# A change to a kernel

A Trainium2 kernel in Tile for eight cores. Each change is traced through the code before it is run; then its result is given, and at the end why.

## The inputs

From the reference program:

~~~python
D_MODEL = 2048
BATCH = 1
SEQ = 256
DEPTH = 2
RET_HEAD_DIM = 256
RET_HEADS = (D_MODEL // 2) // RET_HEAD_DIM
RET_WIDTH = RET_HEADS * RET_HEAD_DIM
RET_CHUNK = 128
POOL_WINDOWS = (2, 4, 8, 16)
POOL_WIDTH = D_MODEL - RET_WIDTH
POOL_GROUP = POOL_WIDTH // len(POOL_WINDOWS)
EVEN_IN = 4 * RET_WIDTH + POOL_WIDTH
ATTN_HEAD_DIM = 64
ATTN_Q_HEADS = D_MODEL // ATTN_HEAD_DIM
ATTN_KV_HEADS = ATTN_Q_HEADS // 8
ATTN_GROUP = ATTN_Q_HEADS // ATTN_KV_HEADS
ATTN_Q_WIDTH = ATTN_Q_HEADS * ATTN_HEAD_DIM
ATTN_KV_WIDTH = ATTN_KV_HEADS * ATTN_HEAD_DIM
ODD_IN = ATTN_Q_WIDTH + 2 * ATTN_KV_WIDTH
WINDOW = 128
ATTN_BLOCK = 128
D_FF = 5632
CONV_WIDTH = 3
N_EVEN = (DEPTH + 1) // 2
N_ODD = DEPTH // 2
DEEPNORM_ALPHA = (2 * DEPTH) ** 0.25
DEEPNORM_BETA = (8 * DEPTH) ** -0.25
LN_EPS = 1e-5
kernel_name = 'hybrid_retention_pool_swa_sink_convffn'
_drawn_inputs = setup_float32
def setup_float32(seed: int = 0) -> dict:
    key = jax.random.key(0)
    ks = jax.random.split(key, 16)
    def nrm(k, shape, scale):
        return jax.random.normal(k, shape, jnp.float32) * scale
    return {
        'x': nrm(ks[0], (BATCH, SEQ, D_MODEL), 1.0),
        'ln_gain': 1.0 + nrm(ks[1], (DEPTH, 2, D_MODEL), 0.02),
        'ln_bias': nrm(ks[2], (DEPTH, 2, D_MODEL), 0.02),
        'even_w_in': nrm(ks[3], (N_EVEN, D_MODEL, EVEN_IN), D_MODEL ** -0.5),
        'pool_w': nrm(ks[4], (N_EVEN, len(POOL_WINDOWS), POOL_GROUP, POOL_GROUP), POOL_GROUP ** -0.5),
        'pool_scale': 1.0 + nrm(ks[5], (N_EVEN, POOL_WIDTH), 0.1),
        'even_w_out': nrm(ks[6], (N_EVEN, D_MODEL, D_MODEL), DEEPNORM_BETA * D_MODEL ** -0.5),
        'attn_w_qkv': nrm(ks[7], (N_ODD, D_MODEL, ODD_IN), D_MODEL ** -0.5),
        'attn_b_qkv': nrm(ks[8], (N_ODD, ODD_IN), 0.02),
        'attn_sinks': nrm(ks[9], (N_ODD, ATTN_Q_HEADS), 0.5),
        'attn_w_out': nrm(ks[10], (N_ODD, ATTN_Q_WIDTH, D_MODEL), DEEPNORM_BETA * ATTN_Q_WIDTH ** -0.5),
        'ffn_w_in': nrm(ks[11], (DEPTH, D_MODEL, 2 * D_FF), D_MODEL ** -0.5),
        'ffn_conv_w': nrm(ks[12], (DEPTH, CONV_WIDTH, 2 * D_FF), CONV_WIDTH ** -0.5),
        'ffn_conv_b': nrm(ks[13], (DEPTH, 2 * D_FF), 0.02),
        'ffn_w_out': nrm(ks[14], (DEPTH, D_FF, D_MODEL), DEEPNORM_BETA * D_FF ** -0.5),
    }
def setup_float32(seed=0):
    import zlib
    import numpy as np
    out = dict(_drawn_inputs(seed))
    spreads = {}
    factors = {'attn_b_qkv': 8.0, 'attn_sinks': 5.103, 'ffn_conv_b': 6.075}
    for name, (base, spread) in spreads.items():
        noise = np.random.default_rng([zlib.crc32(name.encode()), seed]).standard_normal(out[name].shape)
        drawn = base * np.exp(spread * noise) if base else spread * noise
        out[name] = jnp.asarray(drawn.astype(out[name].dtype))
    for name, factor in factors.items():
        out[name] = (out[name] * factor).astype(out[name].dtype)
    return out
def setup_inputs():
    return {k: jnp.asarray(v).astype(jnp.bfloat16) for k, v in setup_float32(0).items()}
~~~

## The kernel

This version passes the check below.

~~~python
import math
import numpy as np
import ml_dtypes
import concourse.bass as bass
from concourse import mybir
from concourse.libnrt import (
    TRN2_NUM_CORES_PER_NODE,
    PhysicalAddress,
    get_dma_mask_from_physical,
    logical_to_physical_core_id,
)
from concourse.kernels.custom_comms.operand import DstId, remote_transfer
BF = mybir.dt.bfloat16
F32 = mybir.dt.float32
ALU = mybir.AluOpType
AF = mybir.ActivationFunctionType
AX = mybir.AxisListType
D = 2048
S = 256
KB = D // 128
ALPHA = float((2 * 2) ** 0.25)
EPS = 1e-5
FF = 5632
FC = FF // 8
NCH = 2
N = S // NCH
NG = N + 2
IN_FLIGHT = 1100 * 1024
ALLC = ("core_a", "core_b", "hbm")
PAIR = ("core_a", "core_b")
def input_shard_spec():
    return {
        "even_w_in": (None, "hbm", None),
        "pool_w": (None, PAIR, None, "hbm"),
        "pool_scale": (None, ALLC),
        "attn_sinks": (None, ALLC),
        "attn_w_out": (None, ALLC, None),
        "ffn_w_out": (None, ALLC, None),
    }
def _tables():
    j = np.arange(128)[:, None].astype(np.float64)
    i = np.arange(128)[None, :].astype(np.float64)
    dec = np.zeros((4, 128, 256))
    pool = np.zeros((4, 128, 384))
    for h in range(4):
        lg = math.log1p(-(2.0 ** (-5.0 - h)))
        sc = 256.0 ** -0.5
        dec[h, :, :128] = np.where(i >= j, np.exp(lg * np.maximum(i - j, 0)), 0.0) * sc
        dec[h, :, 128:] = np.exp(lg * (128 + i - j)) * sc
        w = (2, 4, 8, 16)[h]
        t = np.arange(256)[None, :]
        s = np.arange(256)[:, None]
        p = ((s <= t) & (s > t - w)) / np.minimum(t + 1, w) - (s == t)
        pool[h, :, :256] = p[:128]
        pool[h, :, 256:] = p[128:, 128:]
    slopes = (2.0 ** (-8.0 / 32)) ** np.arange(1, 33)
    slo = np.broadcast_to(slopes.reshape(8, 1, 4), (8, 128, 4)).astype(np.float32)
    hi = slo.astype(ml_dtypes.bfloat16).astype(np.float32)
    slo = np.concatenate([hi, slo - hi], axis=2)
    qi = np.arange(128)[:, None]
    kj = np.arange(256)[None, :]
    delta = 128 + qi - kj
    nd = np.where((delta >= 0) & (delta < 128), -delta, -1e30)
    return (
        dec.astype(np.float32),
        pool.astype(ml_dtypes.bfloat16),
        np.ascontiguousarray(slo).astype(np.float32),
        nd.astype(ml_dtypes.bfloat16),
        np.eye(128).astype(ml_dtypes.bfloat16),
    )
def _pair_plan():
    plans = []
    for slot in (0, 1):
        phys = [logical_to_physical_core_id(lg, slot, trn_type="TRN2") for lg in range(TRN2_NUM_CORES_PER_NODE)]
        to = {}
        for lg, ps in enumerate(phys):
            pd = phys[lg ^ 1]
            to[ps] = (pd, get_dma_mask_from_physical(ps, pd))
        plans.append(to)
    return plans
def kernel(tc, ins, outs):
    nc = tc.nc
    out = outs[0]
    G = [list(range(8))]
    dec_np, pool_np, slo_np, nd_np, id_np = _tables()
    dec_d = nc.inline_tensor(dec_np, name="dec_t")
    pool_d = nc.inline_tensor(pool_np, name="pool_t")
    slo_d = nc.inline_tensor(slo_np, name="slo_t")
    nd_d = nc.inline_tensor(nd_np, name="nd_t")
    id_d = nc.inline_tensor(id_np, name="id_t")
    blk_np = np.kron(np.eye(16), np.full((8, 8), 1.0 / 8)).astype(np.float32)
    blk_d = nc.inline_tensor(blk_np, name="blk_t")
    ET = mybir.EngineType
    with (
        tc.sbuf_pool(name="const", bufs=1) as cp,
        tc.sbuf_pool(name="win", bufs=4) as wip,
        tc.sbuf_pool(name="win1", bufs=2) as wip1,
        tc.sbuf_pool(name="win2", bufs=2) as wip2,
        tc.sbuf_pool(name="wout", bufs=8) as wop,
        tc.sbuf_pool(name="act", bufs=1) as ap_,
        tc.sbuf_pool(name="tmp", bufs=2) as tp,
        tc.sbuf_pool(name="tmp1", bufs=1) as tp1,
        tc.sbuf_pool(name="tmp3", bufs=3) as tp3,
        tc.psum_pool(name="ps", bufs=5) as pp,
        tc.psum_pool(name="ps2", bufs=2) as pp2,
        tc.psum_pool(name="ps3", bufs=1) as pp3,
    ):
        flight = []
        def wait_for(d, name, reason):
            tc.add_manual_dep(d.ins, name,
                              mybir.DependencyInfo(mybir.DependencyClass.Sync, mybir.DependencyReason.DATA), reason=reason)
        def ld(out, in_, limit=IN_FLIGHT):
            d = nc.sync.dma_start(out=out, in_=in_)
            size = 2 * math.prod(out.shape)
            left = limit - size
            for prev, n in reversed(flight):
                if left < n:
                    wait_for(d, prev, "few loads in flight")
                    break
                left -= n
            flight.append((d.ins.name, size))
            return d
        queue = []
        def later(out, in_):
            queue.append((out, in_))
        def pump(size=None, after=None, limit=IN_FLIGHT):
            while queue and (size is None or size > 0):
                o, i = queue.pop(0)
                d = ld(o, i, limit)
                if after is not None:
                    wait_for(d, after.ins.name, "behind an exchange")
                    after = None
                if size is not None:
                    size -= 2 * math.prod(o.shape)
        ident = cp.tile([128, 128], BF, name="ident")
        ld(out=ident[:], in_=id_d[:, :])
        pid = nc.sync.partition_id()
        pair = pid // 2
        half = pid % 2
        krows = lambda a: a.rearrange("(k p) c -> p k c", p=128)
        xin_t = wop.tile([128, D], BF, name="wout")
        xin = [xin_t[:, c * 1024:(c + 1) * 1024] for c in range(NCH)]
        for c in range(NCH):
            ld(out=xin[c], in_=ins["x"][0, c * N:(c + 1) * N, bass.ds(half * 1024, 1024)])
        ewin = ins["even_w_in"]
        win0 = []
        for g, ks in enumerate(((0, 2, 4), (4, 8))):
            t = wip1.tile([128, 8192], BF, name="win1") if g == 0 else wip2.tile([128, 7168], BF, name="win2")
            tv = t[:, 0:5120].rearrange("p (k c) -> p k c", k=4)
            for k, e in zip(ks, ks[1:]):
                rows = slice(k * 128, e * 128)
                for b in range(5):
                    ld(out=tv[:, k - 4 * g:e - 4 * g, b * 256:(b + 1) * 256],
                       in_=krows(ewin[0, rows, bass.ds(b * 1024 + pair * 256, 256)]))
            win0 += [tv[:, k, :] for k in range(4)]
        dec = cp.tile([128, 256], F32, name="dec")
        ld(out=dec[:], in_=dec_d[bass.ds(pair, 1), :, :].rearrange("o p f -> (o p) f"))
        pmat = cp.tile([128, 384], BF, name="pmat")
        ld(out=pmat[:], in_=pool_d[bass.ds(pair, 1), :, :].rearrange("o p f -> (o p) f"))
        pw = cp.tile([128, 2, 128], BF, name="pw")
        ld(out=pw[:], in_=krows(ins["pool_w"][0, 0, :, :]))
        psc_b = cp.tile([128, 1], BF, name="psc_b")
        ld(out=psc_b[:], in_=ins["pool_scale"][0, :].rearrange("(p b) -> p b", b=1))
        ewo = ins["even_w_out"]
        wout0 = []
        for k in range(2):
            t = wop.tile([128, D], BF, name="wout")
            later(out=t[:], in_=ewo[0, bass.ds(k * 1024 + pid * 128, 128), :])
            wout0.append(t[:])
        snd_t = ap_.tile([128, NCH, 8, 2 * N], BF, name="snd")
        snd = [snd_t[:, c] for c in range(NCH)]
        PW = 1280
        snd_f = snd_t[:].rearrange("p c r f -> p (c r f)")
        psnd = snd_f[:, 0:2 * PW].rearrange("p (c f) -> p c f", c=2)
        xo_in = snd_f[:, 2 * PW:2 * PW + NCH * 256].rearrange("p (c f) -> p c f", c=NCH)
        later(out=xo_in, in_=ins["x"][0, :, bass.ds(pid * 256, 256)].rearrange("(c p) f -> p c f", p=N))
        slo = cp.tile([128, 8], F32, name="slo")
        later(out=slo[:], in_=slo_d[bass.ds(pid, 1), :, :].rearrange("o p f -> (o p) f"))
        nd = cp.tile([128, 256], BF, name="nd")
        later(out=nd[:], in_=nd_d[:, :])
        lnr = tp1.tile([128, 4, 2 * N], BF, name="a1")[0:4, 0:2, :]
        for gi, nm in enumerate(("ln_gain", "ln_bias")):
            ld(out=lnr[:, gi, :], in_=ins[nm][:, :, bass.ds(pid * 256, 256)].rearrange("l s f -> (l s) f"))
        def load_conv(l):
            t = cp.tile([8, FC], BF, name=f"cwr{l}")
            for b in range(2):
                later(out=t[b * 4:b * 4 + 3, :], in_=ins["ffn_conv_w"][l, :, bass.ds(b * FF + pid * FC, FC)])
                later(out=t[b * 4 + 3:b * 4 + 4, :], in_=ins["ffn_conv_b"][l:l + 1, bass.ds(b * FF + pid * FC, FC)])
            return t
        def load_ffn_in(l):
            fw = ins["ffn_w_in"]
            cwr = load_conv(l)
            win = []
            for g, (c0, n, kk) in enumerate(((0, 256, 4), (256, 448, 2))):
                if g == 0:
                    ts = [wip.tile([128, 4096], BF, name="win") for b in range(2)]
                else:
                    ts = [wip1.tile([128, 8192], BF, name="win1"), wip2.tile([128, 7168], BF, name="win2")]
                tv = [t[:].rearrange("p (k c) -> p k c", k=KB) for t in ts]
                for b in range(2):
                    for k in range(0, KB, kk):
                        later(out=tv[b][:, k:k + kk, 0:n],
                              in_=krows(fw[l, k * 128:(k + kk) * 128, bass.ds(b * FF + pid * FC + c0, n)]))
                win.append(tv)
            return win, cwr
        def load_ffn_out(l):
            wo = []
            for k in range(6):
                n = 128 if k < 5 else 64
                t = wop.tile([128, D], BF, name="wout")
                for h in range(2):
                    later(out=t[0:n, h * 1024:(h + 1) * 1024],
                       in_=ins["ffn_w_out"][l, k * 128:k * 128 + n, h * 1024:(h + 1) * 1024])
                wo.append(t[:])
            return wo
        ffn0 = load_ffn_in(0)
        wo0 = load_ffn_out(0)
        n_ffn0 = len(queue)
        wq = cp.tile([128, KB, 384], BF, name="wq")
        qw = ins["attn_w_qkv"]
        for k in range(0, KB, 4):
            later(out=wq[:, k:k + 4, 0:256], in_=krows(qw[0, k * 128:(k + 4) * 128, bass.ds(pid * 256, 256)]))
            later(out=wq[:, k:k + 4, 256:320], in_=krows(qw[0, k * 128:(k + 4) * 128, bass.ds(2048 + pair * 64, 64)]))
            later(out=wq[:, k:k + 4, 320:384], in_=krows(qw[0, k * 128:(k + 4) * 128, bass.ds(2304 + pair * 64, 64)]))
        bq = cp.tile([128, 3], BF, name="bq")
        bqi = ins["attn_b_qkv"]
        later(out=bq[:, 0:2], in_=bqi[0, bass.ds(pid * 256, 256)].rearrange("(b p) -> p b", p=128))
        for hh in range(2):
            later(out=bq[hh * 64:hh * 64 + 64, 2:3],
               in_=bqi[0, bass.ds(2048 + hh * 256 + pair * 64, 64)].rearrange("(p i) -> p i", i=1))
        snk_b = cp.tile([128, 4], BF, name="snk_b")
        later(out=snk_b[:], in_=ins["attn_sinks"][0:1, :].broadcast_to((128, 4)))
        wao = []
        for k in range(2):
            t = wop.tile([128, D], BF, name="wout")
            later(out=t[:], in_=ins["attn_w_out"][0, k * 128:(k + 1) * 128, :])
            wao.append(t[:])
        sg = [ap_.tile([128, 256], BF, name=f"sg{c}") for c in range(NCH)]
        ones = cp.tile([128, 128], BF, name="ones")
        identf = cp.tile([128, 128], F32, name="identf")
        nhalf = cp.tile([128, 1], F32, name="nhalf")
        lng_b = cp.tile([128, 2, 4, 2], BF, name="lng_b")
        lng = cp.tile([128, 2, 4, 2], F32, name="lng")
        lnga = cp.tile([128, 2, 2], F32, name="lnga")
        psc = cp.tile([128, 1], F32, name="psc")
        nsnk = cp.tile([128, 4], F32, name="nsnk")
        diag = cp.tile([128, 8, 128], BF, name="diag")
        bqf = cp.tile([128, 3], F32, name="bqf")
        snk = cp.tile([128, 4], F32, name="snk")
        cwf = cp.tile([128, 4, 11], F32, name="cwf")
        dummy = cp.tile([128, 1], F32, name="dummy")
        rs = [ap_.tile([128, 8, 2 * N], BF, name=f"rs{c}") for c in range(NCH)]
        ag = [ap_.tile([128, 8, 2, NG], BF, name=f"ag{c}") for c in range(NCH)]
        zs = [ap_.tile([128, 2, NG], BF, name=f"zs{c}") for c in range(NCH)]
        RM = [ap_.tile([128, 2, N], F32, name=f"RM{c}") for c in range(NCH)]
        base = [ap_.tile([128, N], BF, name=f"base{c}") for c in range(NCH)]
        corr = ap_.tile([128, 12, N], BF, name="corr")
        halo = ap_.tile([128, 6, 2, 2], BF, name="halo")
        sr = [ap_.tile([128, 8, 2], F32, name=f"sr{c}") for c in range(NCH)]
        prcv = [ap_.tile([128, PW], BF, name=f"prcv{c}") for c in range(NCH)]
        xo = [ap_.tile([128, 2, N], BF, name=f"xo{c}") for c in range(NCH)]
        xt = [prcv[c][:, 0:256].rearrange("p (m f) -> p m f", m=8) for c in range(NCH)]
        Pt = [prcv[c][:, 256:1280].rearrange("p (h k) -> p h k", h=4) for c in range(NCH)]
        mm = nc.tensor.matmul
        pst = pp3.tile([128, 512], F32, name="pst")
        def warm(n):
            for _ in range(2 * n):
                mm(pst[:, 384:512], ones[:], ones[:], start=True, stop=True)
        def acc():
            return pp.tile([128, 512], F32, name="acc")
        def table(func):
            nc.scalar.activation(dummy[:], nhalf[:], func)
        with (
            tc.collective(
                replica_groups=G,
                shared_outs=[t[:] for t in rs] + [t[:] for t in ag] + [t[:] for t in sr] + [t[:] for t in prcv],
                sems=4 * NCH * 3 + NCH,
            ) as cc,
            tc.manual_schedule(engines={ET.PE, ET.DVE, ET.Activation, ET.Pool}),
        ):
            sems = list(cc.sems)
            nc.vector.memset(ones[:], 1.0)
            warm(18)
            nc.vector.memset(nhalf[:], -0.5)
            for c in range(NCH):
                nc.gpsimd.memset(base[c][:], 0.0)
            nc.gpsimd.memset(corr[:], 0.0)
            table(AF.Silu)
            nc.gpsimd.tensor_copy(identf[:], ident[:])
            def xk(c, kb):
                return ag[c][:, kb // 2, kb % 2, :]
            xT = [ag[c][:].rearrange("p r b n -> p (r b) n")[:, :, 0:N] for c in range(NCH)]
            for c in range(NCH):
                for g4 in range(2):
                    pt = pp2.tile([128, 4, N], BF, name="tr")
                    for q in range(4):
                        kb = g4 * 4 + q
                        nc.tensor.transpose(pt[:, q, :], xin[c][:, kb * 128:(kb + 1) * 128], ident[:])
                    eng = nc.vector.tensor_copy if g4 % 2 == 0 else nc.scalar.copy
                    eng(xT[c][:, g4 * 4:g4 * 4 + 4, :], pt[:])
                    warm(4)
            pt = pp2.tile([128, 4, N], BF, name="tr")
            for gi in range(2):
                for b in range(2):
                    nc.tensor.transpose(pt[:, gi * 2 + b, 0:4], lnr[:, gi, b * 128:(b + 1) * 128], ident[0:4, 0:4])
            nc.vector.tensor_copy(lng_b[:], pt[:, :, 0:4].rearrange("p (g b) l -> p g l b", g=2))
            nc.gpsimd.tensor_copy(lng[:], lng_b[:])
            nc.gpsimd.tensor_scalar(lnga[:], lng[:, :, 2, :], ALPHA, None, ALU.mult)
            pqk = [acc() for _ in range(NCH)]
            pvg = [acc() for _ in range(NCH)]
            pu = acc()
            for k in range(KB // 2):
                for c in range(NCH):
                    for m in range(4):
                        mm(pqk[c][:, m * N:(m + 1) * N], win0[k][:, m * 128:(m + 1) * 128], xT[c][:, k, :],
                           start=(k == 0 and m == 0), stop=(k == KB // 2 - 1), skip_group_check=True)
                    mm(pvg[c][:], xT[c][:, k, :], win0[k][:, 512:1024], start=(k == 0), stop=(k == KB // 2 - 1))
                    mm(pu[:, c * 256:(c + 1) * 256], xT[c][:, k, :], win0[k][:, 1024:1280],
                       start=(k == 0 and c == 0), stop=(k == KB // 2 - 1), skip_group_check=True)
            ffn1 = load_ffn_in(1)
            warm(24)
            pump(800 * 1024)
            hs, last = [], {}
            for c in range(NCH):
                nc.scalar.copy(psnd[:, c, 0:512], pqk[c][:])
                nc.vector.tensor_copy(psnd[:, c, 512:1024], pvg[c][:])
                last["p2p"] = nc.scalar.copy(psnd[:, c, 1024:1280], pu[:, c * 256:(c + 1) * 256])
            pump(2200 * 1024, after=last["p2p"])
            plans = _pair_plan()
            for c in range(NCH):
                psem = sems[4 * NCH * 3 + c]
                for arm in tc.SwitchCoreId(
                    [ET.Pool], n=TRN2_NUM_CORES_PER_NODE if plans[0] == plans[1] else 4 * TRN2_NUM_CORES_PER_NODE
                ):
                    pd, mask = plans[arm.node_id_4 & 1][arm.pa.phys]
                    pa_ = PhysicalAddress.from_phys(pd)
                    cc.remote_dma_fused([remote_transfer(
                        dst_ids=[DstId(rid=pa_.rid, pnc=pa_.pnc)], dma_engine_mask=mask,
                        remote_sem=psem.sem, src=psnd[:, c, :], dst=prcv[c][:])])
                cc.wait_inc(psem, 16, acquire=[prcv[c][:]])
            for c in range(NCH):
                h = prcv[c]
                nc.vector.tensor_add(h[:], psnd[:, c, :], h[:])
                hs.append(h)
            for c in range(NCH):
                nc.scalar.activation(sg[c][:], hs[c][:, 768:1024], AF.Silu)
            table(AF.Gelu)
            nc.gpsimd.tensor_copy(psc[:], psc_b[:])
            own = nc.tensor.partition_id()
            own = (own % 2) * 128
            def residual_in(c):
                pt = pp2.tile([128, 4, N], BF, name="tr")
                for b in range(2):
                    nc.tensor.transpose(pt[:, b, :], xo_in[:, c, b * 128:(b + 1) * 128], ident[:])
                nc.vector.tensor_copy(xo[c][:], pt[:, 0:2, :])
            def out_proj(c, ys, ws, by_token=False):
                po = [acc() for _ in range(4)]
                first = len(ys) - 2
                def part(g4, lo, hi):
                    for q in range(4):
                        m = ((g4 // 2) * 4 + q) * 2 + g4 % 2 if by_token else g4 * 4 + q
                        for i in range(lo, hi):
                            mm(po[g4][:, q * N:(q + 1) * N], ws[i][:, m * 128:(m + 1) * 128], ys[i],
                               start=(i == 0 and q == 0), stop=(i == len(ys) - 1), skip_group_check=True)
                if first:
                    for g4 in range(4):
                        part(g4, 0, first)
                for g4 in range(4):
                    part(g4, first, len(ys))
                    eng = nc.vector.tensor_copy if g4 % 2 == 0 else nc.scalar.copy
                    if by_token:
                        m8 = (g4 // 2) * 4
                        to = snd[c].rearrange("p s (b t m) -> p s b t m", b=2, t=16)[:, :, g4 % 2, :, m8:m8 + 4]
                        eng(to, po[g4][:].rearrange("p (q s t) -> p s t q", q=4, s=8))
                    else:
                        last["out"] = eng(snd[c][:, 2 * g4:2 * g4 + 2, :].rearrange("p a b -> p (a b)"), po[g4][:])
                    yield
            def exchange_ln(si, c, pe_sum):
                s0, s1, s2 = sems[(si * NCH + c) * 3:(si * NCH + c) * 3 + 3]
                inc = cc.remote_dma_broadcast_einops(rs[c][:], snd[c][:], remote_sem=s0,
                                                     rearrange="R p S f -> S p R f")
                cc.wait_inc(s0, inc, acquire=[rs[c][:]])
                nc.gpsimd.tensor_copy(zs[c][:, :, N:NG].rearrange("p b g -> p g b"), lng_b[:, :, si, :])
                yield
                if pe_sum:
                    pz = acc()
                    for r in range(8):
                        mm(pz[:, 0:2 * N], ident[:], rs[c][:, r, :], start=(r == 0), stop=(r == 7))
                    total = pz[:, 0:2 * N]
                else:
                    a1 = tp1.tile([128, 4, 2 * N], BF, name="a1")
                    nc.vector.tensor_add(a1[:], rs[c][:, 0:4, :], rs[c][:, 4:8, :])
                    a2 = tp1.tile([128, 2, 2 * N], BF, name="a2")
                    nc.vector.tensor_add(a2[:], a1[:, 0:2, :], a1[:, 2:4, :])
                    a3 = tp.tile([128, 2 * N], BF, name="a3")
                    nc.vector.tensor_add(a3[:], a2[:, 0, :], a2[:, 1, :])
                    total = a3[:]
                z = tp.tile([128, 2, N], BF, name="z")
                nc.vector.scalar_tensor_tensor(z[:].rearrange("p a b -> p (a b)"),
                                               xo[c][:].rearrange("p a b -> p (a b)"), ALPHA, total,
                                               ALU.mult, ALU.add)
                nc.scalar.mul(zs[c][:, 0, 0:N], z[:, 0, :], lng[:, 0, si, 0:1])
                last["z"] = nc.vector.tensor_scalar(zs[c][:, 1, 0:N], z[:, 1, :], lng[:, 0, si, 1:2], None, ALU.mult)
                inc = cc.remote_dma_broadcast_einops(
                    ag[c][:].rearrange("p r b n -> p r (b n)"), zs[c][:].rearrange("p b n -> p (b n)"),
                    remote_sem=s2, repeat="R p f -> S p R f")
                cc.wait_inc(s2, inc, acquire=[ag[c][:]])
                zq = tp.tile([128, 2, N], BF, name="zq")
                nc.scalar.activation(zq[:], z[:], AF.Square)
                yield
                for j, src in enumerate((z, zq)):
                    for b in range(2):
                        mm(pst[:, j:j + 1], src[:, b, :], ones[:, 0:1], start=(b == 0), stop=(b == 1))
                row = tp.tile([128, 2], F32, name="row")
                nc.scalar.mul(row[:], pst[:, 0:2], 1.0 / D)
                inc = cc.remote_dma_broadcast_einops(sr[c][:], row[:], remote_sem=s1, repeat="R p f -> S p R f")
                cc.wait_inc(s1, inc, acquire=[sr[c][:]])
                yield
                sm = tp.tile([128, 2], F32, name="sm")
                nc.vector.tensor_reduce(sm[:], sr[c][:].rearrange("p r f -> p f r"), AX.X, ALU.add)
                nv = tp.tile([128, 1], F32, name="nv")
                nc.vector.scalar_tensor_tensor(nv[:], sm[:, 0:1], sm[:, 0:1], sm[:, 1:2], ALU.mult, ALU.subtract)
                ve = tp.tile([128, 1], F32, name="ve")
                nc.vector.tensor_scalar(ve[:], nv[:], -1.0, EPS, ALU.mult, ALU.add)
                rm = tp.tile([128, 4], F32, name="rm")
                nc.gpsimd.tensor_tensor(rm[:, 0:1], ve[:], nhalf[:], ALU.pow)
                nc.vector.tensor_scalar(rm[:, 2:3], sm[:, 0:1], -1.0, None, ALU.mult)
                nc.vector.tensor_mul(rm[:, 3:4], ve[:], rm[:, 0:1])
                nc.vector.tensor_mul(rm[:, 1:2], rm[:, 2:3], rm[:, 0:1])
                yield
                mm(pst[0:2, 256:384], rm[:, 2:4], identf[:], start=True, stop=True)
                for j in range(2):
                    mm(pst[:, j * N:(j + 1) * N], rm[:, j:j + 1].broadcast_to((128, 128)), identf[:], start=True, stop=True)
                nc.vector.tensor_copy(base[c][0:2, :], pst[0:2, 256:384])
                rmf = RM[c][:].rearrange("p a n -> p (a n)")
                nc.scalar.copy(rmf, pst[:, 0:2 * N])
                yield
                bc = lambda t, j: t[:, j * N:(j + 1) * N].rearrange("p (o n) -> p o n", o=1).broadcast_to((128, 2, N))
                t1 = tp1.tile([128, 2, N], F32, name="t1")
                nc.gpsimd.tensor_mul(t1[:], z[:], bc(rmf, 0))
                nc.gpsimd.tensor_add(t1[:], t1[:], bc(rmf, 1))
                if si < 2:
                    for b in range(2):
                        nc.gpsimd.tensor_scalar(xo[c][:, b, :], t1[:, b, :], lng[:, 0, si, b:b + 1],
                                                lng[:, 1, si, b:b + 1], ALU.mult, ALU.add)
                else:
                    xs = xo[c][:].rearrange("p b n -> p (b n)").rearrange("p (s b t) -> p s b t", s=8, b=2)
                    for b in range(2):
                        nc.gpsimd.tensor_scalar(xs[:, :, b, :], t1[:, b, :].rearrange("p (s t) -> p s t", s=8),
                                                lnga[:, 0, b:b + 1], lnga[:, 1, b:b + 1], ALU.mult, ALU.add)
                    sx = sems[(3 * NCH + c) * 3 + 1]
                    inc = cc.remote_dma_broadcast_einops(
                        xt[c], xo[c][:].rearrange("p b n -> p (b n)").rearrange("p (s f) -> p s f", s=8),
                        remote_sem=sx, rearrange="R p S f -> S p R f")
                    cc.wait_inc(sx, inc, acquire=[xt[c]])
                yield
            def finish_ln(c):
                s0, _, s2 = sems[(3 * NCH + c) * 3:(3 * NCH + c) * 3 + 3]
                inc = cc.remote_dma_broadcast_einops(rs[c][:], snd[c], remote_sem=s0, rearrange="R p S f -> S p R f")
                cc.wait_inc(s0, inc, acquire=[rs[c][:]])
                xq = tp.tile([128, 2, N], BF, name="z")
                for b in range(2):
                    nc.gpsimd.tensor_copy(xq[:, b, :].rearrange("p (t m) -> p t m", m=8),
                                          xt[c].rearrange("p m (b t) -> p b t m", b=2)[:, b, :, :])
                yield
                z = acc()
                for b in range(2):
                    mm(z[:, b * 128:(b + 1) * 128], xq[:, b, :], ident[:],
                       start=(b == 0), stop=False, skip_group_check=True)
                for r in range(8):
                    for b in range(2):
                        mm(z[:, b * 128:(b + 1) * 128], rs[c][:, r, b * 128:(b + 1) * 128], ident[:],
                           start=False, stop=(r == 7), skip_group_check=True)
                bst = tp.tile([128, 6], F32, name="bst")
                nc.vector.bn_stats(bst[:], z[:, 0:256])
                mv = tp.tile([128, 2], F32, name="mv")
                nc.vector.bn_aggr(mv[:], bst[:])
                nc.vector.scalar_tensor_tensor(mv[:, 1:2], mv[:, 0:1], mv[:, 0:1], mv[:, 1:2], ALU.mult, ALU.add)
                yield
                mm(pst[:, 0:2], dec[:, 0:128], mv[:], start=True, stop=True)
                sm = tp.tile([128, 2], F32, name="sm")
                nc.vector.tensor_copy(sm[:], pst[:, 0:2])
                nv = tp.tile([128, 1], F32, name="nv")
                nc.vector.scalar_tensor_tensor(nv[:], sm[:, 0:1], sm[:, 0:1], sm[:, 1:2], ALU.mult, ALU.subtract)
                ve = tp.tile([128, 1], F32, name="ve")
                nc.vector.tensor_scalar(ve[:], nv[:], -1.0, EPS, ALU.mult, ALU.add)
                rr = tp.tile([128, 1], F32, name="rr")
                nc.gpsimd.tensor_tensor(rr[:], ve[:], nhalf[:], ALU.pow)
                t1 = tp1.tile([128, 2, N], F32, name="t1")
                t1f = t1[:].rearrange("p b n -> p (b n)")
                nc.vector.scalar_tensor_tensor(t1f, z[:, 0:256], sm[:, 0:1], sg[0][:], ALU.subtract, ALU.mult)
                yield
                ft = tp.tile([128, 256], BF, name="a3")
                nc.vector.scalar_tensor_tensor(ft[:], t1f, rr[:, 0:1], sg[1][:], ALU.mult, ALU.add)
                got = ag[c][:].rearrange("p r b n -> p r (b n)")[:, :, 0:256]
                inc = cc.remote_dma_broadcast_einops(got, ft[:], remote_sem=s2, repeat="R p f -> S p R f")
                cc.wait_inc(s2, inc, acquire=[got])
                nc.sync.dma_start(out=out[0, c * N:(c + 1) * N, :].flatten().rearrange("(r p f) -> p r f", r=8, p=128),
                                  in_=got)
                yield
            def run(gen):
                for _ in gen:
                    pass
            ys = [[ap_.tile([128, N], BF, name=f"y{c}_{i}") for i in range(6)] for c in range(NCH)]
            def norm_rows(ph, slots, nb, bias=None):
                wc = tp.tile([128, 3, 2], BF, name="wc")
                cols = ph.rearrange("p (b n) -> p b n", n=NG)[:, :, N:NG]
                if bias is None:
                    nc.vector.tensor_copy(wc[:, 0:nb, :], cols)
                else:
                    nc.vector.tensor_copy(wc[:, 0:nb, 0:1], cols[:, :, 0:1])
                    nc.vector.tensor_add(wc[:, 0:nb, 1], cols[:, :, 1], bias)
                yield
                pt = pp2.tile([128, 4, N], BF, name="tr")
                for b in range(nb):
                    nc.tensor.transpose(pt[0:2, b, :], wc[:, b, :], ident[:])
                nc.scalar.copy(corr[0:2, slots:slots + nb, :], pt[0:2, 0:nb, :])
                yield
            def ffn_in(win, seq):
                def main(c, i, b, ph):
                    nn = NG if c == 0 else N
                    for k in range(KB):
                        if i < 2:
                            w = win[0][b][:, k, i * 128:(i + 1) * 128]
                        elif i < 5:
                            w = win[1][b][:, k, (i - 2) * 128:(i - 1) * 128]
                        else:
                            w = win[1][0][:, k, 384:512]
                        mm(ph[:, b * NG:b * NG + nn], w, xk(c, k)[:, 0:nn], start=(k == 0 and b == 0),
                           stop=(k == KB - 1), skip_group_check=True)
                def corrected(c, i, ph):
                    for b in range(2 if i < 5 else 1):
                        mm(ph[:, b * NG:b * NG + N], corr[:, 2 * i + b, :], base[c][:], start=False, stop=True,
                           skip_group_check=True)
                def conv(c, i, ph):
                    nb = 2 if i < 5 else 1
                    hb = tp3.tile([128, 2, 2 + N], BF, name="hb")
                    nc.scalar.copy(hb[:, 0:nb, 0:2], halo[:, i, 0:nb, :])
                    nc.vector.tensor_mul(hb[:, 0:nb, 2:2 + N],
                                         ph[:, 0:nb * NG].rearrange("p (b n) -> p b n", n=NG)[:, :, 0:N],
                                         RM[c][:, 0:1, :].broadcast_to((128, nb, N)))
                    cis = [b * 5 + i if i < 5 else 10 for b in range(nb)]
                    t0 = tp.tile([128, 2, N], BF, name="cv")
                    t2 = tp.tile([128, 2, N], BF, name="cx")
                    for b, ci in enumerate(cis):
                        nc.scalar.activation(t0[:, b, :], hb[:, b, 2:2 + N], AF.Identity, scale=cwf[:, 2, ci:ci + 1],
                                             bias=cwf[:, 3, ci:ci + 1])
                        nc.gpsimd.tensor_scalar(t2[:, b, :], hb[:, b, 0:N], cwf[:, 0, ci:ci + 1], None, ALU.mult)
                    if c == 0:
                        nc.scalar.copy(halo[:, i, 0:nb, :], hb[:, 0:nb, N:N + 2])
                    yield
                    t1 = tp.tile([128, 2, N], BF, name="cw")
                    for b, ci in enumerate(cis):
                        nc.vector.tensor_scalar(t1[:, b, :], hb[:, b, 1:1 + N], cwf[:, 1, ci:ci + 1], None, ALU.mult)
                    nc.vector.tensor_add(t0[:, 0:nb, :], t0[:, 0:nb, :], t1[:, 0:nb, :])
                    nc.vector.tensor_add(t1[:, 0:nb, :], t0[:, 0:nb, :], t2[:, 0:nb, :])
                    hc = [t1[:, b, :] for b in range(2)]
                    m = 128 if i < 5 else 64
                    ge = tp.tile([128, N], BF, name="ge")
                    nc.scalar.activation(ge[0:m, :], hc[0][0:m, :], AF.Gelu)
                    if i < 5:
                        val = hc[1]
                    else:
                        nc.vector.tensor_copy(hc[1][0:64, :], hc[0][64:128, :])
                        val = hc[1][0:64, :]
                    yield
                    nc.vector.tensor_mul(ys[c][i][0:m, :], ge[0:m, :], val)
                    yield
                ahead, late = None, []
                def convolve():
                    for g in late:
                        next(g)
                        next(g)
                    late.clear()
                def evacuate(r):
                    late.append(conv(*r))
                    next(late[-1])
                for c, i in seq:
                    ph = acc()
                    main(c, i, 0, ph)
                    convolve()
                    yield
                    if ahead:
                        next(ahead[3])
                    if i < 5:
                        main(c, i, 1, ph)
                    if ahead:
                        corrected(*ahead[:3])
                    ahead_new = None
                    if c == 0:
                        nb = 2 if i < 5 else 1
                        rows = norm_rows(ph[:, 0:nb * NG], 2 * i, nb)
                        next(rows)
                        ahead_new = (c, i, ph, rows)
                    else:
                        corrected(c, i, ph)
                    if ahead:
                        evacuate(ahead[:3])
                    if c == 1:
                        evacuate((c, i, ph))
                    ahead = ahead_new
                    yield
                if ahead:
                    next(ahead[3])
                    corrected(*ahead[:3])
                    evacuate(ahead[:3])
                convolve()
            def mixer(c, res):
                qT = lambda b, cc_: hs[cc_][:, b * N:(b + 1) * N]
                kT = lambda b, cc_: hs[cc_][:, 256 + b * N:256 + (b + 1) * N]
                ps = acc()
                for j in range(c + 1):
                    for b in range(2):
                        mm(ps[:, j * N:(j + 1) * N], kT(b, j), qT(b, c), start=(b == 0), stop=(b == 1))
                pq = acc()
                for b in range(2):
                    for j in range(c + 1):
                        off = 256 if j == 1 else c * 128
                        mm(pq[:, b * N:(b + 1) * N], hs[j][:, 1024 + b * 128:1152 + b * 128], pmat[:, off:off + 128],
                           start=(j == 0), stop=(j == c))
                sT = tp.tile([128, 2, N], BF, name="pT")
                for j in range(c + 1):
                    dd = dec[:, 0:128] if j == c else dec[:, 128:256]
                    nc.vector.tensor_mul(sT[:, j, :], ps[:, j * N:(j + 1) * N], dd)
                pl = tp.tile([128, 2, N], BF, name="yat")
                nc.scalar.copy(pl[:].rearrange("p a b -> p (a b)"), pq[:, 0:2 * N])
                yield
                py = acc()
                for j in range(c + 1):
                    mm(py[:, 0:256], sT[:, j, :], hs[j][:, 512:768], start=(j == 0), stop=(j == c))
                pz = acc()
                for b in range(2):
                    mm(pz[:, 0:N], pw[:, b, :], pl[:, b, :], start=(b == 0), stop=(b == 1))
                yp = tp.tile([128, N], BF, name="yp")
                nc.scalar.mul(yp[:], pz[:, 0:N], psc[:, 0:1])
                bst = tp.tile([128, 6], F32, name="bst")
                nc.vector.bn_stats(bst[:], py[:, 0:256])
                mv = tp.tile([128, 2], F32, name="mv")
                nc.vector.bn_aggr(mv[:], bst[:])
                ve = tp.tile([128, 1], F32, name="ve")
                nc.vector.tensor_scalar(ve[:], mv[:, 1:2], EPS, None, ALU.add)
                rr = tp.tile([128, 1], F32, name="rr")
                nc.gpsimd.tensor_tensor(rr[:], ve[:], nhalf[:, 0:1], ALU.pow)
                yc = tp1.tile([128, 256], F32, name="yc")
                nc.vector.scalar_tensor_tensor(yc[:], py[:, 0:256], mv[:, 0:1], sg[c][:], ALU.subtract, ALU.mult)
                yg = tp.tile([128, 256], BF, name="yg")
                nc.vector.tensor_scalar(yg[:], yc[:], rr[:, 0:1], None, ALU.mult)
                yield
                pt = pp2.tile([128, 4, N], BF, name="tr")
                nc.tensor.transpose(pt[:, 0, :], yg[:, bass.ds(own, 128)], ident[:])
                yr = tp.tile([128, N], BF, name="yr")
                nc.vector.tensor_copy(yr[:], pt[:, 0, :])
                res += [yr[:], yp[:]]
                yield
            exs = {}
            def start(si, c, pe_sum=True):
                exs[si, c] = exchange_ln(si, c, pe_sum) if si < 3 else finish_ln(c)
                next(exs[si, c])
            def step(si, c):
                next(exs[si, c])
            y0, y1 = [], []
            m0, m1 = mixer(0, y0), mixer(1, y1)
            next(m0)
            next(m0)
            warm(4)
            next(m1)
            next(m0)
            run(out_proj(0, y0, wout0))
            start(0, 0)
            pump(1024 * 1024, after=last["out"])
            residual_in(0)
            next(m1)
            step(0, 0)
            pump(256 * 1024, after=last["z"])
            next(m1)
            residual_in(1)
            for n, _ in enumerate(out_proj(1, y1, wout0)):
                if n == 1:
                    step(0, 0)
            for gi, nm in enumerate(("ln_gain", "ln_bias")):
                for t in range(16):
                    later(out=sg[gi][t * 8:t * 8 + 8, :], in_=ins[nm][1, 1, :].rearrange("(m f) -> m f", m=8))
            later(out=dec[:, 0:128], in_=blk_d[:, :])
            start(0, 1)
            pump(after=last["out"])
            qa = ap_.tile([128, 4, N], BF, name="qa")
            kv = ap_.tile([128, S], BF, name="kv")
            va_ = ap_.tile([128, NCH, 64], BF, name="va_")
            def attn_prep():
                nc.gpsimd.memset(qa[64:128, :, :], 0.0)
                nc.gpsimd.tensor_copy(snk[:], snk_b[:])
                nc.gpsimd.tensor_scalar(nsnk[:], snk[:], -1.0, None, ALU.mult)
                for j in range(8):
                    nc.gpsimd.tensor_scalar(diag[:, j, :], ident[:], slo[:, j:j + 1], None, ALU.mult)
            def ffn_prep(win, wo):
                nc.gpsimd.memset(halo[:], 0.0)
                nc.gpsimd.memset(wo[5][64:128, :], 0.0)
                for c in range(NCH):
                    nc.gpsimd.memset(ys[c][5][64:128, :], 0.0)
                pt = pp2.tile([128, 4, N], BF, name="tr")
                ptf = pt[:].rearrange("p a b -> p (a b)")
                for i in range(6):
                    w = 128 if i < 5 else 64
                    nc.tensor.transpose(ptf[0:w, i * 8:i * 8 + 8], win[1][:, i * 128:i * 128 + w], ident[0:8, 0:8])
                nc.vector.tensor_copy(cwf[:, :, 0:10].rearrange("p q (b i) -> p i b q", b=2),
                                      ptf[:, 0:40].rearrange("p (i b q) -> p i b q", i=5, b=2))
                for b in range(2):
                    nc.vector.tensor_copy(cwf[b * 64:b * 64 + 64, :, 10], ptf[0:64, 40 + b * 4:44 + b * 4])
            def pack_tail(win):
                nc.vector.tensor_copy(win[0][1][0][:, :, 448:512], win[0][1][1][:, :, 384:448])
            ya = [[y[:] for y in ys[c]] for c in range(NCH)]
            ffn_prep(ffn0, wo0)
            warm(4)
            seq = [(0, 0), (0, 1), (1, 0), (1, 1)] + [(c, i) for c in range(2) for i in range(2, 6)]
            for n, _ in enumerate(ffn_in(ffn0[0], seq)):
                if n == 0:
                    step(0, 0)
                if n == 1:
                    step(0, 0)
                    step(0, 1)
                if n in (2, 3, 4):
                    step(0, 1)
                if n == 13:
                    pack_tail(ffn0)
                if n == 16:
                    attn_prep()
            table(AF.Exp)
            step(0, 0)
            run(out_proj(0, ya[0], wo0))
            start(1, 0, pe_sum=False)
            step(0, 1)
            for n, _ in enumerate(out_proj(1, ya[1], wo0)):
                if n == 0:
                    step(1, 0)
                if n in (2, 3):
                    step(1, 0)
            start(1, 1, pe_sum=False)
            wo1 = load_ffn_out(1)
            pump()
            def attn_chunk(c):
                nk = (c + 1) * N
                k0 = 128 if c == 0 else 0
                hg = 4 if c == 0 else 2
                sc = [acc() for _ in range(4 // hg)]
                pss = [sc[h // hg][:, (h % hg) * nk:(h % hg + 1) * nk] for h in range(4)]
                for h in range(4):
                    first = (h == 0) if c == 0 else (h % 2 == 0)
                    for j in range(2):
                        mm(pss[h], diag[:, j * 4 + h, :], nd[:, k0:256], start=(first and j == 0), stop=False,
                           skip_group_check=True)
                pa = acc()
                nn = NG if c == 0 else N
                yield
                for m in range(3):
                    for k in range(KB):
                        mm(pa[:, m * NG:m * NG + nn], wq[:, k, m * 128:(m + 1) * 128], xk(c, k)[:, 0:nn],
                           start=(k == 0 and m == 0), stop=(k == KB - 1), skip_group_check=True)
                    if c == 0 and m == 1:
                        g = norm_rows(pa[:, 0:2 * NG], 0, 2, bq[:, 0:2])
                        next(g)
                if c == 0:
                    next(g)
                    g = norm_rows(pa[:, 2 * NG:3 * NG], 2, 1, bq[:, 2:3])
                    next(g)
                    next(g)
                yield
                for m in range(3):
                    mm(pa[:, m * NG:m * NG + N], corr[:, m, :], base[c][:], start=False, stop=True, skip_group_check=True)
                nc.vector.tensor_mul(kv[:, c * N:(c + 1) * N], pa[:, 2 * NG:2 * NG + N], RM[c][:, 0, :])
                for h in range(4):
                    pb, m = (h % 2) * 64, h // 2
                    nc.vector.scalar_tensor_tensor(qa[0:64, h, :], pa[pb:pb + 64, m * NG:m * NG + N], 0.125,
                                                   RM[c][pb:pb + 64, 0, :], ALU.mult, ALU.mult)
                warm(5)
                ptt = pp2.tile([128, 4, N], BF, name="tr")
                nc.tensor.transpose(ptt[:, 0, :], kv[:, c * N:(c + 1) * N], ident[:])
                nc.scalar.copy(va_[:, c, :], ptt[:, 0, 64:128])
                mx = tp.tile([128, 4], F32, name="mx")
                nm = tp.tile([128, 4], F32, name="nm")
                ls = tp.tile([128, 4], F32, name="ls")
                es = tp.tile([128, 4], F32, name="es")
                rd = tp.tile([128, 4], F32, name="rd")
                for h in range(4):
                    mm(pss[h], qa[:, h, :], kv[:, 0:nk], start=False, stop=True,
                       skip_group_check=True)
                P = Pt[c]
                for g in range(0, 4, hg):
                    nc.vector.tensor_reduce(mx[:, g:g + hg], sc[g // hg][:].rearrange("p (h k) -> p h k", h=hg), AX.X, ALU.max)
                    nc.vector.scalar_tensor_tensor(nm[:, g:g + hg], mx[:, g:g + hg], -1.0, nsnk[:, g:g + hg], ALU.mult, ALU.min)
                    for h in range(g, g + hg):
                        nc.scalar.activation(P[:, h, 0:nk], pss[h], AF.Exp, bias=nm[:, h:h + 1], accum_out=ls[:, h:h + 1])
                nc.vector.tensor_add(es[:], snk[:], nm[:])
                nc.scalar.activation(es[:], es[:], AF.Exp)
                yield
                if c == 1:
                    warm(8)
                po = acc()
                ptt = None
                hp = 4 // (c + 1)
                for g in range(0, 4, hp):
                    ptt = pp2.tile([128, 4, N], BF, name="tr")
                    for h in range(g, g + hp):
                        for j in range(c + 1):
                            nc.tensor.transpose(ptt[:, (h - g) * (c + 1) + j, :], P[:, h, j * N:(j + 1) * N], ident[:])
                    pT = tp.tile([128, 4, N], BF, name="pT4")
                    for e in range(2):
                        eng = nc.vector.tensor_copy if e == 0 else nc.scalar.copy
                        eng(pT[:, 2 * e:2 * e + 2, :], ptt[:, 2 * e:2 * e + 2, :])
                    for h in range(g, g + hp):
                        for j in range(c + 1):
                            mm(po[:, h * 64:(h + 1) * 64], pT[:, (h - g) * (c + 1) + j, :], va_[:, j, :],
                               start=(j == 0), stop=(j == c))
                nc.vector.tensor_add(rd[:], ls[:], es[:])
                nc.vector.reciprocal(rd[:], rd[:])
                yt = tp.tile([128, 4, 64], BF, name="yg")
                nc.vector.tensor_mul(yt[:], po[:, 0:256].rearrange("p (h d) -> p h d", h=4),
                                     rd[:].rearrange("p (h o) -> p h o", o=1).broadcast_to((128, 4, 64)))
                ptt = pp2.tile([128, 4, N], BF, name="tr")
                for m in range(2):
                    nc.tensor.transpose(ptt[:, m, :], yt[:].rearrange("p h d -> p (h d)")[:, m * 128:(m + 1) * 128], ident[:])
                yat = tp.tile([128, 2, N], BF, name="yat")
                nc.vector.tensor_copy(yat[:], ptt[:, 0:2, :])
                yield from out_proj(c, [yat[:, 0, :], yat[:, 1, :]], wao)
            a0, a1 = attn_chunk(0), attn_chunk(1)
            next(a0)
            warm(10)
            step(1, 0)
            next(a0)
            step(1, 1)
            step(1, 0)
            next(a0)
            step(1, 1)
            next(a1)
            next(a1)
            step(1, 1)
            for n, _ in enumerate(a0):
                if n == 1:
                    step(1, 1)
                    step(1, 1)
                if n == 2:
                    next(a1)
            start(2, 0, pe_sum=False)
            table(AF.Gelu)
            ffn_prep(ffn1, wo1)
            step(2, 0)
            for n, _ in enumerate(a1):
                if n in (0, 2):
                    step(2, 0)
            pack_tail(ffn1)
            start(2, 1, pe_sum=False)
            g = ffn_in(ffn1[0], [(0, i) for i in range(6)] + [(1, i) for i in range(6)])
            for n, _ in enumerate(g):
                if n == 0:
                    step(2, 0)
                if n in (1, 3, 6, 8):
                    step(2, 1)
                if n == 13:
                    step(2, 0)
                if n == 15:
                    run(out_proj(0, ya[0], wo1, True))
                    start(3, 0)
                if n in (18, 20, 22):
                    step(3, 0)
            step(2, 1)
            for n, _ in enumerate(out_proj(1, ya[1], wo1, True)):
                if n == 20:
                    step(3, 0)
            start(3, 1)
            for _ in range(3):
                step(3, 1)
~~~

## The check

Each version is built for the chip and then run in the instruction-level simulator with its race detector on. The run must end, and the outputs must be finite and agree with the reference within bounds. A version can fail by a data race, a semaphore race, a deadlock, NaN or inf, wrong values, a read of memory that it has not written, or a refusal by the build. The simulator fills memory that was never written with NaN and refuses most reads of bytes that still belong to an earlier tile. Tile gives a tile its slot at its first write; tiles of one tag take their slots in the order in which the code first writes them, while other ready work may be reordered; a deadlock over slots is found when the kernel is built. The race detector takes semaphore waits and drains, with what follows from them, as order. Queue order serves between TensorE's matmuls and transposes, except in the row-tile case below; on another engine it does not order a compute instruction's write after an earlier compute instruction's read, whatever the distance. It also counts as data races, when nothing orders them, two engines on one PSUM bank and 32-partition quadrant, reads included; two matmuls from different row tiles of one tiling mode into one bank and quadrant; and two Pool instructions in which different Q7 cores both read or both write the same 16 partitions, the cores being counted from each operand's start partition. A wait on an engine's compute instruction covers its earlier compute instructions. Most reads of SBUF or PSUM bytes last written under another tensor's name are refused, padding included.

## Change 1, to the kernel above

~~~diff
--- before.py
+++ after.py
@@ -677,9 +677,9 @@
             for n, _ in enumerate(out_proj(1, y1, wout0)):
                 if n == 1:
                     step(0, 0)
+            lrows = [pmat[0:8, 0:256], pw[:].rearrange("p b f -> p (b f)")[0:8, :]]
             for gi, nm in enumerate(("ln_gain", "ln_bias")):
-                for t in range(16):
-                    later(out=sg[gi][t * 8:t * 8 + 8, :], in_=ins[nm][1, 1, :].rearrange("(m f) -> m f", m=8))
+                later(out=lrows[gi], in_=ins[nm][1, 1, :].rearrange("(m f) -> m f", m=8))
             later(out=dec[:, 0:128], in_=blk_d[:, :])
             start(0, 1)
             pump(after=last["out"])
@@ -842,6 +842,13 @@
             start(2, 0, pe_sum=False)
             table(AF.Gelu)
             ffn_prep(ffn1, wo1)
+            pick = tp.tile([128, N], BF, name="yp")
+            nc.gpsimd.tensor_copy(pick[0:8, :].rearrange("p (t m) -> p t m", m=8),
+                                  ident[0:8, 0:8].rearrange("p (o m) -> p o m", o=1).broadcast_to((8, 16, 8)))
+            pl = acc()
+            for gi in range(2):
+                mm(pl[:, gi * 256:(gi + 1) * 256], pick[0:8, :], lrows[gi], start=(gi == 0), stop=True, skip_group_check=True)
+                nc.scalar.copy(sg[gi][:], pl[:, gi * 256:(gi + 1) * 256])
             step(2, 0)
             for n, _ in enumerate(a1):
                 if n in (0, 2):
~~~

### Trace

1. The hunks.
 - Hunk 1: drops 32 loads of [8,256] into `sg[0]`, `sg[1]`. It adds two loads of [8,256] into `pmat[0:8, 0:256]` and into `pw` viewed as [128,256], rows 0:8, queued ahead of the `dec` load.
 - Hunk 2: adds `pick` (pool `tp`, tag `yp`, [128,128] bf16), one Pool copy, one `acc` bank `pl`, two matmuls with K=8, and two ScalarE copies into `sg`. No collective semaphore and no new tag is touched.

2. Are `pmat` and `pw` dead when overwritten? `pmat` is read only in the first stage of `mixer` (`pmat[:, off:off + 128]`) and `pw` only in the second (`pw[:, b, :]`). `m0` gets three `next` calls before `run(out_proj(0, y0, wout0))`. `m1` gets its third before `residual_in(1)`. The new `later` lines come after that, and the DMA exists only from `pump(after=last["out"])`. Every old reader is therefore traced earlier, and Tile makes the write wait on PE. No later line reads either tile except through `lrows`.

3. Load shapes: the source `"(m f) -> m f", m=8` is [8,256]. `pmat[0:8, 0:256]` is [8,256] and `pw` gives 2*128 = 256 columns. `ld` counts 4096 bytes each. The first item still in the queue carries the `after` wait, and the byte limit adds only waits on earlier loads. Could the loads be stuck behind a slot? Ahead of them are the remaining `ffn0` loads and the `wo0`, `wq`, `bq`, `snk_b`, `wao` and `ffn1` loads. The sixth `wo0` tile needs the `wop` slot freed by `xin_t`, `wao` needs `wop` slots freed by `wout0`, and `ffn1` needs the third `win1`/`win2` tile, freed by `win0`. All those releases precede `pl` in the code, so no cycle forms.

4. `pick`: `pick[0:8, :]` as (t m) is [8,16,8]. The source `ident[0:8, 0:8]` becomes [8,1,8] and is broadcast to [8,16,8]. Both operands are SBUF, legal for Pool, which the skill's PSUM page bars only from PSUM. pick[k, 8t+m] = (k==m): column 0 picks row 0, column 67 picks row 3, column 127 picks row 7. All 128 columns of the eight rows are written before `pick[0:8, :]` is read, so nothing of the old `yp` is seen.
 Slot: tag `yp` has two slots, used by the mixers' two tiles. The third takes one released by `out_proj(0, y0, ...)` or `out_proj(1, y1, ...)`, both finished. Pool neighbours are the memsets of `halo`, `wo[5]` and `ys`, on different bytes. `pick` and `ident` both start at partition 0, so the core mapping does not shift.

5. Does `pl = acc()` find a bank out of five? `a1` has had three `next` calls: two explicit and one at n == 2. Its third stage ends after the `Exp` activations, so the last reads of its `sc` (two banks) and `pa` are traced already. Its `po` is not yet written. `a0` has run out, with all four `out_proj` banks evacuated. `start(2, 0, pe_sum=False)` takes no `acc`, and `ffn_prep` uses `tr`. Every older holder is released by earlier instructions. `pl` itself ends at its two copies, before the rest of `a1`. No slot deadlock.

6. Matmuls: lhsT is [8,128] and rhs [8,256], both bf16 from partition 0, with 256 fp32 columns each, 2048 bytes in all: one bank. For gi=0, `start` clears the written-bits of the whole bank over all four quadrants and writes columns 0:256. For gi=1, with no `start`, columns 256:512 have clear bits and are overwritten. Stale sums cannot enter. Both matmuls use the same row tile, so no row-tile clash arises.

7. Does the ScalarE read of columns 0:256 meet the second matmul on the same bank? The matmul for gi=1 follows the copy for gi=0 in the code. Tile orders two engines within one PSUM tensor by bank, so PE waits for that copy. The copy depends only on the first matmul and earlier ScalarE work, so PE and ScalarE do not wait in a circle.

8. Values and consumer: out[p,f] = lrows[p % 8, f]. The old loads put row m at partition 8t+m, so they agree. One product by 1.0 plus zeros in fp32, then a bf16 copy, is exact. `sg[0]` stays gain and `sg[1]` bias. Old `sg` readers are the mixers' `scalar_tensor_tensor`; new readers are in `finish_ln`, started by `start(3, 0)` much later. Both edges are DVE/ScalarE dependencies that Tile tracks. `dec[:, 0:128]` is still loaded.

9. Weighing: no fault remains. The riskiest access is the second matmul into the bank ScalarE is reading, closed by Tile's bank-level ordering and by `start=(gi == 0)` for the bits. The narrow K=8 is legal as an operand slice from partition 0. The forecast is a pass with unchanged values.

Verdict before the run: it passes the check (chance of passing: 90 in 100).

### Result

The version passed the check.

## Why change 1 passed

A near version read memory that it had not written, or went out of bounds:

~~~text
concourse.bass_interp.WorkerFailure: Worker process crashed during simulation: 1 (exit code 1), 2 (exit code 1), 3 (exit code 1), 4 (exit code 1), 5 (exit code 1), 6 (exit code 1), 7 (exit code 1), 8 (exit code 1)
Worker 1 raised ValueError: sg0_186: access pattern [[2048, 16], [1, 2048]] at element offset 0, with 2-byte elements, spans bytes [0, 4096) of each partition, counted from the tensor's first byte there, but the tensor's bytes there are [0, 512). On trn2 a run past the end does not wrap into the next partition: it lands on whatever is allocated after the tensor in the same one. Keep the access inside the tensor, or allocate one tensor that covers the whole range
[cut]
~~~

From that version to this one:

~~~diff
--- before.py
+++ after.py
@@ -678,7 +678,7 @@
                 if n == 1:
                     step(0, 0)
+            lrows = [pmat[0:8, 0:256], pw[:].rearrange("p b f -> p (b f)")[0:8, :]]
             for gi, nm in enumerate(("ln_gain", "ln_bias")):
-                later(out=sg[gi][:].rearrange("(t m) f -> t m f", t=16),
-                      in_=ins[nm][1, 1:2, :].rearrange("o (m f) -> o m f", m=8).broadcast_to((16, 8, 256)))
+                later(out=lrows[gi], in_=ins[nm][1, 1, :].rearrange("(m f) -> m f", m=8))
             later(out=dec[:, 0:128], in_=blk_d[:, :])
             start(0, 1)
@@ -843,4 +843,11 @@
             table(AF.Gelu)
             ffn_prep(ffn1, wo1)
+            pick = tp.tile([128, N], BF, name="yp")
+            nc.gpsimd.tensor_copy(pick[0:8, :].rearrange("p (t m) -> p t m", m=8),
+                                  ident[0:8, 0:8].rearrange("p (o m) -> p o m", o=1).broadcast_to((8, 16, 8)))
+            pl = acc()
+            for gi in range(2):
+                mm(pl[:, gi * 256:(gi + 1) * 256], pick[0:8, :], lrows[gi], start=(gi == 0), stop=True, skip_group_check=True)
+                nc.scalar.copy(sg[gi][:], pl[:, gi * 256:(gi + 1) * 256])
             step(2, 0)
             for n, _ in enumerate(a1):
~~~

The place most easily broken is the replication of eight parameter rows over 128 partitions. The near version did it with one DMA into `sg[gi][:].rearrange("(t m) f -> t m f", t=16)`, whose second dimension `m` steps whole partitions.

The message shows that view as `[[2048, 16], [1, 2048]]` on `sg0_186`: 8 × 256 = 2048 elements, 4096 bytes, run along one partition, where the tensor holds 512. The rule is in the message, and the Trainium skill's DMA page agrees: the partition comes from dim 0 alone, and later steps stay inside that partition's row.

Here `later(out=lrows[gi], ...)` writes [8,256]: dim 0 is the partition, 256 elements fill 512 bytes, and the `pw` view merges `b` and `f` inside one partition.

The spreading moves to `pick`, where column 8t+m selects row m, so the matmul puts row m on partition 8t+m.

Reusing `pmat` and `pw` holds because both mixers have traced their last reads before these loads are queued. In PSUM, `start=(gi == 0)` clears the bank's written-bits once, and gi=1 overwrites columns 256:512. Its wait for the gi=0 copy is Tile's same-bank ordering.

On a chip. No chip run of this version is shown, and a pass in the simulator leaves that open.

The trace in hindsight. The forecast was right. Steps 2, 4 and 6 decided it: `pmat` and `pw` are dead, `pick` maps correctly and the bank is cleared once.

One step has false words. Step 7: "depends only on the first matmul and earlier ScalarE work". The copy writes `sg[gi]`, which the mixers' `scalar_tensor_tensor` read on DVE, so it also waits for those reads; they are traced earlier, and no circle arises.

Step 3 checked the destination's shape but never tested which dimension steps partitions, the near version's fault. The pass settles, for the simulator, the slots of `yp` and `acc`, the bank order and the replicated values. No step rested on left-out lines.

To carry over. When a change spreads rows over partitions by DMA, check that the SBUF view steps partitions in dim 0 only and that its later dimensions fit inside the tensor's bytes in one partition. Where a matmul does the spreading instead, check the selector's column map and the last readers of the reused tiles.
